# A change to a kernel

A Trainium2 kernel in Tile. Each change is traced through the code before it is run; then its result is given, and at the end why.

## The inputs

From the reference program:

~~~python
D_MODEL = 2048
BATCH = 1
SEQ = 256
DEPTH = 1
CHUNK = 64
HEAD_DIM = 128
MIX_WIDTH = D_MODEL
N_HEADS_FOX = MIX_WIDTH // (2 * HEAD_DIM)
N_HEADS_SB = MIX_WIDTH // (2 * HEAD_DIM)
WIDTH_FOX = N_HEADS_FOX * HEAD_DIM
WIDTH_SB = N_HEADS_SB * HEAD_DIM
IN_COLS = 3 * WIDTH_FOX + N_HEADS_FOX + 3 * WIDTH_SB
D_FF = ((8 * D_MODEL // 3 + 255) // 256) * 256
CONV_WIDTH = 3
Q_BLOCK = 128
EPS = 1e-6
kernel_name = "fox_stickbreak_hybrid_convffn"
_drawn_inputs = setup_inputs
def setup_inputs(seed: int = 0) -> dict:
    key = jax.random.key(seed)
    ks = jax.random.split(key, 14)
    nrm = jax.random.normal
    f32 = jnp.float32
    return {
        "x": nrm(ks[0], (BATCH, SEQ, D_MODEL), f32),
        "attn_norm": 1.0 + 0.02 * nrm(ks[1], (DEPTH, D_MODEL), f32),
        "w_in": nrm(ks[2], (DEPTH, D_MODEL, IN_COLS), f32) * D_MODEL ** -0.5,
        "b_forget": 3.0 + 0.5 * nrm(ks[3], (DEPTH, N_HEADS_FOX), f32),
        "q_norm": 1.0 + 0.02 * nrm(ks[4], (DEPTH, HEAD_DIM), f32),
        "k_norm": 1.0 + 0.02 * nrm(ks[5], (DEPTH, HEAD_DIM), f32),
        "out_norm_fox": 1.0 + 0.02 * nrm(ks[6], (DEPTH, WIDTH_FOX), f32),
        "out_norm_sb": 1.0 + 0.02 * nrm(ks[7], (DEPTH, WIDTH_SB), f32),
        "w_out": nrm(ks[8], (DEPTH, MIX_WIDTH, D_MODEL), f32) * MIX_WIDTH ** -0.5,
        "ffn_norm": 1.0 + 0.02 * nrm(ks[9], (DEPTH, D_MODEL), f32),
        "w_up": nrm(ks[10], (DEPTH, D_MODEL, 2 * D_FF), f32) * D_MODEL ** -0.5,
        "conv_w": nrm(ks[11], (DEPTH, CONV_WIDTH, 2 * D_FF), f32) * CONV_WIDTH ** -0.5,
        "conv_b": 0.02 * nrm(ks[12], (DEPTH, 2 * D_FF), f32),
        "w_down": nrm(ks[13], (DEPTH, D_FF, D_MODEL), f32) * D_FF ** -0.5,
    }
def setup_inputs(seed=0):
    import zlib
    import numpy as np
    out = dict(_drawn_inputs(seed))
    spreads = {}
    factors = {'q_norm': 6.291,
     'k_norm': 5.396,
     'out_norm_fox': 5.074,
     'out_norm_sb': 5.313,
     'ffn_norm': 4.844,
     'conv_b': 5.169}
    for name, (base, spread) in spreads.items():
        noise = np.random.default_rng([zlib.crc32(name.encode()), seed]).standard_normal(out[name].shape)
        drawn = base * np.exp(spread * noise) if base else spread * noise
        out[name] = __import__('jax').numpy.asarray(drawn.astype(out[name].dtype))
    for name, factor in factors.items():
        out[name] = (out[name] * factor).astype(out[name].dtype)
    return out
~~~

## The kernel

This version passes the check below. Lines that stand in the diff are not repeated here, as marked.

~~~python
# ... lines 1 to 3 stand in the diff
from concourse import mybir
from concourse._compat import with_exitstack
F32 = mybir.dt.float32
F32R = mybir.dt.float32r
AF = mybir.ActivationFunctionType
ALU = mybir.AluOpType
AX = mybir.AxisListType
P = 128
D = 2048
S = 256
NT = S // P
KT = D // P
HD = 128
NH = 8
WF = NH * HD
IN_COLS = 6 * WF + NH
DFF = 5632
NFT = DFF // P
# ... lines 22 to 30 stand in the diff
def hybrid_layer(
    ctx: ExitStack,
    tc: tile.TileContext,
    x: bass.AP,
    attn_norm: bass.AP,
    w_in: bass.AP,
    b_forget: bass.AP,
    q_norm: bass.AP,
    k_norm: bass.AP,
    out_norm_fox: bass.AP,
    out_norm_sb: bass.AP,
    w_out: bass.AP,
    ffn_norm: bass.AP,
    w_up: bass.AP,
    conv_w: bass.AP,
    conv_b: bass.AP,
    w_down: bass.AP,
    cst: bass.AP,
    out: bass.AP,
):
    nc = tc.nc
    act, dve = nc.scalar, nc.vector
    act.preload_act_table_set("natural_log_exp_and_others")
    xf = x.rearrange("b s d -> (b s) d")
    of = out.rearrange("b s d -> (b s) d")
    wi, wo, wu, wd = w_in[0], w_out[0], w_up[0], w_down[0]
    const = ctx.enter_context(tc.tile_pool(name="const", bufs=1))
    wpool = ctx.enter_context(tc.tile_pool(name="wpool", bufs=3))
    big = ctx.enter_context(tc.tile_pool(name="big", bufs=1))
    small = ctx.enter_context(tc.tile_pool(name="small", bufs=4))
    psa = ctx.enter_context(tc.tile_pool(name="psa", bufs=4, space=bass.MemoryType.PSUM))
# ... lines 62 to 97 stand in the diff
        u = small.tile([P, n], F32, name="rs_u", tag=f"rs_u{n}")
        dve.tensor_scalar(a, ss, scale, EPS, op0=ALU.mult, op1=ALU.add)
        act.activation(y, a, AF.Ln)
        act.activation(y, y, AF.Exp, scale=-0.5)
        dve.tensor_tensor(u, a, y, op=ALU.mult)
        dve.tensor_tensor(u, u, y, op=ALU.mult)
# ... lines 104 to 146 stand in the diff
        lo = wpool.tile([P, 2048], F32R, name="w_lo", tag="w_lo", bufs=2)
        n = a * b
        r3 = raw[:, :n].rearrange("p (a b) -> p a b", a=a)
        with tc.high_priority(offset=AHEAD):
            nc.sync.dma_start(r3, src)
            act.copy(hi[:, :n], raw[:, :n])
            dve.tensor_tensor(lo[:, :n], raw[:, :n], f32(hi[:, :n]), op=ALU.subtract)
        return (
            hi[:, :n].rearrange("p (a b) -> p a b", a=a),
            lo[:, :n].rearrange("p (a b) -> p a b", a=a),
# ... lines 157 to 167 stand in the diff
                lh = lhs(k + i)
                for t in range(NT):
                    lhi = lh[:, 0, t * P : (t + 1) * P]
                    llo = lh[:, 1, t * P : (t + 1) * P]
                    o = acc[t][:, :cols]
                    nc.tensor.matmul(o, lhi, hi[:, i, :], start=first, stop=False)
# ... lines 174 to 256 stand in the diff
            o = oT[group * NH + h]
            act.activation(o[:, 0, :], po, AF.Identity, scale=g[:, h : h + 1])
            dve.scalar_tensor_tensor(
                o[:, 1, :], po, g[:, h : h + 1], f32(o[:, 0, :]), op0=ALU.mult, op1=ALU.subtract
            )
            if h == 0:
                act.activation(ssq[group], po, AF.Square)
            else:
# ... lines 265 to 282 stand in the diff
            l = small.tile([P, NT], F32, name="l", tag="l")
            pr = tmp.tile([P, 3, P], F32, name="pr", tag="pr")
            p0, p1 = pr[:, 0, :], pr[:, 1:3, :].rearrange("p a b -> p (a b)")
            act.activation(p0, s0, AF.Exp, bias=nm[:, 0:1], accum_out=l[:, 0:1])
            act.activation(p1, s1, AF.Exp, bias=nm[:, 1:2], accum_out=l[:, 1:2])
            rl = small.tile([P, NT], F32, name="rl", tag="rl")
# ... lines 289 to 317 stand in the diff
            ps = psb.tile([P, 3, P], F32, name="ps_z", tag="s")
            z0, z1 = ps[:, 0:2, :].rearrange("p a b -> p (a b)"), ps[:, 2, :]
            zz = ps.rearrange("p a b -> p (a b)")
            mm = nc.tensor.matmul
            mm(z0, k[:, :P], q, start=True, stop=False)
            mm(z1, k[:, P:], q[:, P:], start=False, stop=False)
            mm(ps[:, 0, :], identR, maskS, start=False, stop=False)
            mm(z1, identR, maskS, start=False, stop=True)
            e = tmp.tile([P, 3 * P], F32, name="e", tag="pr")
# ... lines 327 to 390 stand in the diff
    for u in up:
        dve.memset(u[:, 0:2], 0.0)
    n_up = 0
    def convolved(ps, f):
        nonlocal n_up
        u = up[n_up % nu]
        n_up += 1
        t2 = ff.tile([P, S], F32, name="t2", tag="t2", bufs=3)
        act.copy(t2, ps[:, S:])
        dve.tensor_tensor(t2, ps[:, :S], t2, op=ALU.add)
        dve.tensor_tensor(u[:, 2:], t2, R, op=ALU.mult)
        a = ff.tile([P, S], F32, name="cv", tag="cv", bufs=6)
        act.activation(
            a, u[:, 2:], AF.Identity, scale=ccol[:, 2, f : f + 1], bias=ccol[:, 3, f : f + 1]
        )
        for w in range(2):
            dve.scalar_tensor_tensor(
# ... lines 408 to 434 stand in the diff
        for f in range(f_lo, f_hi, 2):
            gate = up_pair(f)
            val = up_pair(NFT + f)
            for j in range(2):
                sg = ff.tile([P, S], F32, name="sg", tag="sg")
                act.activation(sg, gate[j], AF.Silu)
                dve.tensor_tensor(sg, sg, val[j], op=ALU.mult)
                g2 = ff.tile([P, 2, S], F32R, name="g2", tag="g2", bufs=24)
                act.copy(g2[:, 0, :], sg)
                dve.tensor_tensor(g2[:, 1, :], sg, f32(g2[:, 0, :]), op=ALU.subtract)
                gT[f + j] = g2
        for c in range(4):
            acc = token_major(lambda k: gT[f_lo + k], wd, f_lo, f_hi - f_lo, 512 * c, 512)
            for t in range(NT):
                xs = xt[t][:, c * 512 : (c + 1) * 512]
                dve.tensor_tensor(xs, acc[t], xs, op=ALU.add)
                if n_part == len(FFN_PARTS) - 1:
                    nc.sync.dma_start(of[t * P : (t + 1) * P, c * 512 : (c + 1) * 512], xs)
def _constants():
    import numpy as np
    c = np.zeros((P, C_COLS), np.float32)
    i, j = np.arange(P)[:, None], np.arange(P)[None, :]
    c[:, C_ID : C_ID + P] = i == j
    c[:, C_TRI : C_TRI + P] = i <= j
    c[:, C_ONE : C_ONE + P] = 1.0
    c[:, C_NTRI : C_NTRI + P] = np.where(i >= j, -1.0, 0.0)
    c[:, C_NONE : C_NONE + P] = -1.0
# ... lines 462 to 468 stand in the diff
    r[:, R_01] = p < 16
    r[:, R_2] = np.where((p >= 16) & (p < 24), -1.0, 0.0)
    r[:, R_3] = np.where((p >= 24) & (p < 32), -1.0, 0.0)
    for h in range(NH):
        r[:, R_H + h] = (p % NH == h) & (p < 32)
    return c
_INS = [
    "x", "attn_norm", "w_in", "b_forget", "q_norm", "k_norm", "out_norm_fox", "out_norm_sb",
    "w_out", "ffn_norm", "w_up", "conv_w", "conv_b", "w_down",
]
_OUTS = [((1, S, D), "float32")]
def kernel(**inputs):
    import numpy as _np
    import concourse.bacc as _bacc
    import concourse.tile as _tile
    from concourse import mybir as _mybir
    from concourse.bass_utils import run_bass_kernel_spmd as _run
    nc = _bacc.Bacc("TRN2", target_bir_lowering=False, num_devices=1)
    given = {name: _np.ascontiguousarray(inputs[name]) for name in _INS}
    given["cst"] = _constants()
    arrays, args = {}, []
    for name, a in given.items():
        arrays[f"in_{name}_dram"] = a
        args.append(nc.dram_tensor(f"in_{name}_dram", a.shape, _mybir.dt.from_np(a.dtype), kind="ExternalInput").ap())
    for i, (shape, dtype) in enumerate(_OUTS):
        dt = _mybir.dt.from_np(_np.dtype(dtype))
        args.append(nc.dram_tensor(f"out_{i}_dram", shape, dt, kind="ExternalOutput").ap())
    with _tile.TileContext(nc) as tc:
        hybrid_layer(tc, *args)
    r = _run(nc, [arrays], core_ids=[0])
    got = tuple(r.results[0][f"out_{i}_dram"] for i in range(len(_OUTS)))
    return got[0]
~~~

## The check

Each version is built for the chip and then run in the instruction-level simulator with its race detector on. The run must end, and the outputs must be finite and agree with the reference within bounds. A version can fail by a data race, a semaphore race, a deadlock, NaN or inf, wrong values, a read of memory that it has not written, or a refusal by the build. The simulator fills memory that was never written with NaN and refuses most reads of bytes that still belong to an earlier tile. Tile gives a tile its slot at its first write; tiles of one tag take their slots in the order in which the code first writes them, while other ready work may be reordered; a deadlock over slots is found when the kernel is built. The race detector takes semaphore waits and drains, with what follows from them, as order. Queue order serves between TensorE's matmuls and transposes, except in the row-tile case below; on another engine it does not order a compute instruction's write after an earlier compute instruction's read, whatever the distance. It also counts as data races, when nothing orders them, two engines on one PSUM bank and 32-partition quadrant, reads included; two matmuls from different row tiles of one tiling mode into one bank and quadrant; and two Pool instructions in which different Q7 cores both read or both write the same 16 partitions, the cores being counted from each operand's start partition. A wait on an engine's compute instruction covers its earlier compute instructions. Most reads of SBUF or PSUM bytes last written under another tensor's name are refused, padding included.

## Change 1, to the kernel above

~~~diff
--- before.py
+++ after.py
@@ -1,3 +1,4 @@
+from collections import deque
 from contextlib import ExitStack
 import concourse.bass as bass
 import concourse.tile as tile
@@ -22,9 +23,12 @@
 EPS = 1e-6
 BIG = -1.0e30
 QSCALE = HD ** -0.5
-C_ID, C_TRI, C_ONE, C_NTRI, C_NONE, C_MF, C_MS, C_ROW = (P * i for i in range(8))
+C_ID, C_TRI, C_ONE = (P * i for i in range(3))
+C_ROW = 3 * P
 R_A, R_B, R_C, R_01, R_2, R_3, R_H = 0, 1, 2, 3, 4, 5, 6
-C_COLS = C_ROW + R_H + NH
+C_MF = C_ROW + R_H + NH
+C_MS, C_NTRI, C_NONE = (C_MF + P * i for i in range(1, 4))
+C_COLS = C_MF + 4 * P
 AHEAD = 200
 FFN_PARTS = [(0, 16), (16, 32), (32, 44)]
 @with_exitstack
@@ -62,36 +66,33 @@
     psb = ctx.enter_context(tc.tile_pool(name="psb", bufs=2, space=bass.MemoryType.PSUM))
     def f32(t):
         return t.bitcast(F32)
-    cs = const.tile([P, C_COLS], F32, name="cs")
-    nc.scalar.dma_start(cs[:, :P], cst[:, :P])
-    xt = [big.tile([P, D], F32, name=f"xt{t}") for t in range(NT)]
-    for c in range(4):
-        for t in range(NT):
-            nc.sync.dma_start(
-                xt[t][:, c * 512 : (c + 1) * 512],
-                xf[t * P : (t + 1) * P, c * 512 : (c + 1) * 512],
-            )
+    NC2 = 2 * NFT
+    cs = const.tile([P, C_MF], F32, name="cs")
     prow = const.tile([50, P], F32, name="prow")
-    for r, (src, n) in enumerate(
-        ((attn_norm, KT), (ffn_norm, KT), (out_norm_fox, NH), (out_norm_sb, NH), (q_norm, 1), (k_norm, 1))
-    ):
-        r0 = (0, KT, 2 * KT, 2 * KT + NH, 2 * KT + 2 * NH, 2 * KT + 2 * NH + 1)[r]
-        nc.scalar.dma_start(prow[r0 : r0 + n, :], src[0].rearrange("(n p) -> n p", p=P))
-    nc.scalar.dma_start(cs[:, P:], cst[:, P:])
+    crow = const.tile([NC2, 4, P], F32, name="crow")
     bf = const.tile([P, NH], F32, name="bf")
-    nc.scalar.dma_start(bf, b_forget.to_broadcast([P, NH]))
-    NC2 = 2 * NFT
-    crow = const.tile([NC2, 4, P], F32, name="crow")
-    nc.scalar.dma_start(crow[:, :3, :], conv_w[0].rearrange("w (n p) -> n w p", p=P))
-    nc.scalar.dma_start(crow[:, 3, :], conv_b[0].rearrange("(n p) -> n p", p=P))
+    x2 = big.tile([P, NT, D], F32, name="x2")
+    xt = [x2[:, t, :] for t in range(NT)]
+    nc.sync.dma_start(cs[:, :P], cst[:, :P])
+    nc.sync.dma_start(prow[:KT, :], attn_norm[0].rearrange("(n p) -> n p", p=P))
     ident = cs[:, C_ID : C_ID + P]
     tri = cs[:, C_TRI : C_TRI + P]
     tri_one = cs[:, C_TRI : C_TRI + 2 * P]
     ones = cs[:, C_ONE : C_ONE + P]
-    ntri = cs[:, C_NTRI : C_NTRI + P]
-    none = cs[:, C_NONE : C_NONE + P]
     def row(i):
         return cs[:, C_ROW + i : C_ROW + i + 1]
+    def load_parameters(masks):
+        r0 = KT
+        for src, n in (
+            (ffn_norm, KT), (out_norm_fox, NH), (out_norm_sb, NH), (q_norm, 1), (k_norm, 1)
+        ):
+            nc.scalar.dma_start(prow[r0 : r0 + n, :], src[0].rearrange("(n p) -> n p", p=P))
+            r0 += n
+        nc.scalar.dma_start(cs[:, P:], cst[:, P:C_MF])
+        nc.scalar.dma_start(masks, cst[:, C_MF:])
+        nc.scalar.dma_start(bf, b_forget.to_broadcast([P, NH]))
+        nc.scalar.dma_start(crow[:, :3, :], conv_w[0].rearrange("w (n p) -> n w p", p=P))
+        nc.scalar.dma_start(crow[:, 3, :], conv_b[0].rearrange("(n p) -> n p", p=P))
     def rsqrt(out_, ss, scale, n):
         a = small.tile([P, n], F32, name="rs_a", tag=f"rs_a{n}")
         y = small.tile([P, n], F32, name="rs_y", tag=f"rs_y{n}")
@@ -104,43 +105,58 @@
         dve.tensor_scalar(u, u, -0.5, 1.5, op0=ALU.mult, op1=ALU.add)
         dve.tensor_tensor(out_, y, u, op=ALU.mult)
     pcol = const.tile([P, 50], F32, name="pcol")
-    pp = psb.tile([P, 512], F32, name="pp", tag="t")
-    nc.tensor.transpose(pp[:, :50], prow, ident[:50, :50])
-    dve.tensor_copy(pcol, pp[:, :50])
-    g_attn, g_ffn = pcol[:, 0:KT], pcol[:, KT : 2 * KT]
+    ga = const.tile([P, KT], F32, name="ga")
+    g_ffn = pcol[:, KT : 2 * KT]
     g_fox, g_sb = pcol[:, 2 * KT : 2 * KT + NH], pcol[:, 2 * KT + NH : 2 * KT + 2 * NH]
     g_q, g_k = pcol[:, 48:49], pcol[:, 49:50]
+    def columns(dst, rows, n):
+        pp = psb.tile([P, 512], F32, name="pp", tag="t")
+        nc.tensor.transpose(pp[:, :n], rows, ident[:n, :n])
+        dve.tensor_copy(dst, pp[:, :n])
     hT = big.tile([P, KT, 2, S], F32R, name="hT")
-    def transposed_split(src, c, g):
-        for k2 in range(2):
-            ps = psb.tile([P, 2, S], F32, name="ps_x", tag="t")
-            for j in range(2):
-                k = 4 * c + 2 * k2 + j
-                for t in range(NT):
-                    nc.tensor.transpose(
-                        ps[:, j, t * P : (t + 1) * P], src[t][:, k * P : (k + 1) * P], ident
-                    )
-            for j in range(2):
-                k = 4 * c + 2 * k2 + j
-                act.activation(hT[:, k, 0, :], ps[:, j, :], AF.Identity, scale=g[:, k : k + 1])
-                dve.scalar_tensor_tensor(
-                    hT[:, k, 1, :], ps[:, j, :], g[:, k : k + 1], f32(hT[:, k, 0, :]),
-                    op0=ALU.mult, op1=ALU.subtract,
+    def transposed_split(k, g):
+        ps = psb.tile([P, 2, S], F32, name="ps_x", tag="t")
+        for j in range(2):
+            for t in range(NT):
+                nc.tensor.transpose(
+                    ps[:, j, t * P : (t + 1) * P], xt[t][:, (k + j) * P : (k + j + 1) * P], ident
                 )
-    for c in range(4):
-        transposed_split(xt, c, g_attn)
-    def sums_of_squares(src, ss, c):
+        for j in range(2):
+            i = k + j
+            act.activation(hT[:, i, 0, :], ps[:, j, :], AF.Identity, scale=g[:, i : i + 1])
+            dve.scalar_tensor_tensor(
+                hT[:, i, 1, :], ps[:, j, :], g[:, i : i + 1], f32(hT[:, i, 0, :]),
+                op0=ALU.mult, op1=ALU.subtract,
+            )
+    def sums_of_squares(ss, c):
         for t in range(NT):
-            junk = small.tile([P, 512], F32, name="junk", tag="junk", bufs=1)
-            act.activation(junk, src[t][:, c * 512 : (c + 1) * 512], AF.Square, accum_out=ss[:, t, c : c + 1])
-    ss1 = const.tile([P, NT, 4], F32, name="ss1")
-    for c in range(4):
-        sums_of_squares(xt, ss1, c)
-    rstd1 = const.tile([P, NT], F32, name="rstd1")
-    ssum = small.tile([P, NT], F32, name="ssum", tag="ssum")
-    dve.tensor_reduce(ssum, ss1, axis=AX.X, op=ALU.add)
-    rsqrt(rstd1, ssum, 1.0 / D, NT)
-    ccol = const.tile([P, 4, NC2], F32, name="ccol")
+            junk = tmp.tile([P, 512], F32, name="junk", tag="raw", bufs=4)
+            act.activation(junk, xt[t][:, c * 512 : (c + 1) * 512], AF.Square, accum_out=ss[:, t, c : c + 1])
+    def token_factors(ss, n):
+        rstd = const.tile([P, NT], F32, name=f"rstd{n}")
+        ssum = small.tile([P, NT], F32, name="ssum", tag="ssum")
+        dve.tensor_reduce(ssum, ss, axis=AX.X, op=ALU.add)
+        rsqrt(rstd, ssum, 1.0 / D, NT)
+        dg = []
+        for t in range(NT):
+            dg.append(small.tile([P, P], F32, name="dg", tag="dg", bufs=2))
+            dve.tensor_scalar(dg[t], ident, rstd[:, t : t + 1], None, op0=ALU.mult)
+        return rstd, dg
+    def in_every_partition(dg, n):
+        R = const.tile([P, S], F32, name=f"R{n}")
+        pr = psb.tile([P, S], F32, name="pr", tag="t")
+        for t in range(NT):
+            nc.tensor.matmul(pr[:, t * P : (t + 1) * P], ones, dg[t], start=t == 0, stop=t == NT - 1)
+        dve.tensor_copy(R, pr)
+        return R
+    waiting = deque()
+    def step():
+        for g in list(waiting)[:2]:
+            if next(g, g) is g:
+                waiting.remove(g)
+    def finish():
+        while waiting:
+            step()
     def weights(src, a, b):
         raw = wpool.tile([P, 2048], F32, name="w_raw", tag="w_raw")
         hi = wpool.tile([P, 2048], F32R, name="w_hi", tag="w_hi", bufs=2)
@@ -157,11 +173,12 @@
         )
     def rows_of(w, k0, n, c0, cols):
         return w[k0 * P : (k0 + n) * P, c0 : c0 + cols].rearrange("(k p) c -> p k c", p=P)
-    def token_major(lhs, w, k0, nk, c0, cols):
+    def token_major(lhs, w, k0, nk, c0, cols, pieces=None, before=None):
         acc = [psa.tile([P, 512], F32, name=f"acc{t}", tag="acc") for t in range(NT)]
         k = 0
-        while k < nk:
-            n = min(4, nk - k)
+        for n in pieces or [4] * (nk // 4):
+            if before:
+                before(k, n)
             hi, lo = weights(rows_of(w, k0 + k, n, c0, cols), n, cols)
             for i in range(n):
                 first, last = k + i == 0, k + i == nk - 1
@@ -174,83 +191,63 @@
                     nc.tensor.matmul(o, lhi, lo[:, i, :], start=False, stop=False)
                     nc.tensor.matmul(o, llo, hi[:, i, :], start=False, stop=last)
             k += n
+            step()
+        return acc
+    n_acc = 0
+    def feature_major(w, c0, spare):
+        nonlocal n_acc
+        acc = []
+        for j in range(2):
+            pool, tag = (psa, "acc") if n_acc % 3 or not spare else (psb, "s")
+            acc.append(pool.tile([P, 512], F32, name="pu", tag=tag))
+        n_acc += 1
+        for kh in range(2):
+            hi, lo = weights(rows_of(w, 8 * kh, 8, c0, 2 * P), 8, 2 * P)
+            for i in range(8):
+                k = 8 * kh + i
+                for j in range(2):
+                    fs = slice(j * P, (j + 1) * P)
+                    nc.tensor.matmul(
+                        acc[j], hi[:, i, fs], hT[:, k].rearrange("p a b -> p (a b)"),
+                        start=k == 0, stop=False,
+                    )
+                    nc.tensor.matmul(
+                        acc[j][:, S:], lo[:, i, fs], hT[:, k, 0, :], start=False, stop=k == KT - 1
+                    )
+            step()
         return acc
     with ExitStack() as actx:
         at = actx.enter_context(tc.tile_pool(name="at", bufs=1))
         tmp = actx.enter_context(tc.tile_pool(name="tmp", bufs=2))
-        identR = at.tile([P, P], F32R, name="identR")
-        maskF = at.tile([P, P], F32R, name="maskF")
-        maskS = at.tile([P, P], F32R, name="maskS")
-        dve.tensor_copy(identR, ident)
-        dve.tensor_copy(maskF, cs[:, C_MF : C_MF + P])
-        dve.tensor_copy(maskS, cs[:, C_MS : C_MS + P])
-        def project(c0, cols):
-            return token_major(lambda k: hT[:, k], wi, 0, KT, c0, cols)
+        def project(c0, cols, **kw):
+            return token_major(lambda k: hT[:, k], wi, 0, KT, c0, cols, **kw)
         def scaled(dst, ps, t):
             act.activation(dst, ps, AF.Identity, scale=rstd1[:, t : t + 1])
-        vA = at.tile([P, NT, WF], F32, name="vA")
-        lf = at.tile([P, NT, NH], F32, name="lf")
-        for j in range(3):
-            acc = project(2 * WF + 344 * j, 344)
-            n = 344 if j < 2 else 336
-            for t in range(NT):
-                scaled(vA[:, t, 344 * j : 344 * j + n], acc[t][:, :n], t)
-                if j == 2:
-                    dve.scalar_tensor_tensor(
-                        lf[:, t, :], acc[t][:, 336:344], rstd1[:, t : t + 1], bf,
-                        op0=ALU.mult, op1=ALU.add,
-                    )
-        la = tmp.tile([P, NT, NH], F32, name="la", tag="la")
-        act.activation(la, lf, AF.Abs)
-        act.activation(la, la, AF.Exp, scale=-1.0)
-        act.activation(la, la, AF.Ln, bias=1.0)
-        dve.scalar_tensor_tensor(lf, lf, 0.0, la, op0=ALU.min, op1=ALU.subtract)
-        lrep = tmp.tile([P, NT, 16, NH], F32, name="lrep", tag="t1", bufs=3)
-        for t in range(NT):
-            dve.tensor_copy(lrep[:, t], lf[:, t, :].unsqueeze(1).to_broadcast([P, 16, NH]))
-        pc = psb.tile([P, 512], F32, name="pc", tag="t")
-        l0 = lrep[:, 0].rearrange("p a b -> p (a b)")
-        l1 = lrep[:, 1].rearrange("p a b -> p (a b)")
-        nc.tensor.matmul(pc[:, :S], l0, tri_one, start=True, stop=False)
-        nc.tensor.matmul(pc[:, P:S], l1, tri, start=False, stop=True)
-        chi = at.tile([P, S], F32R, name="chi")
-        clo = tmp.tile([P, S], F32, name="clo", tag="t1", bufs=3)
-        act.copy(chi, pc[:, :S])
-        dve.tensor_tensor(clo, pc[:, :S], f32(chi), op=ALU.subtract)
-        cL = at.tile([P, S], F32R, name="cL")
-        cR = at.tile([P, S], F32, name="cR")
-        ct = tmp.tile([P, S], F32, name="ct", tag="t1", bufs=3)
-        dve.tensor_scalar(ct, clo, row(R_B), row(R_C), op0=ALU.mult, op1=ALU.add)
-        dve.scalar_tensor_tensor(cL, f32(chi), row(R_A), ct, op0=ALU.mult, op1=ALU.add)
-        ct2 = tmp.tile([P, S], F32, name="ct2", tag="t1", bufs=3)
-        dve.tensor_scalar(ct2, clo, row(R_3), row(R_01), op0=ALU.mult, op1=ALU.add)
-        dve.scalar_tensor_tensor(cR, f32(chi), row(R_2), ct2, op0=ALU.mult, op1=ALU.add)
         def to_heads(dst, rows, t, scale):
             ps = psb.tile([P, 4, P], F32, name="ps_h", tag="t")
             for h in range(4):
                 nc.tensor.transpose(ps[:, h, :], rows[:, h * HD : (h + 1) * HD], ident)
             act.activation(dst[:, :, t * P : (t + 1) * P], ps, AF.Identity, scale=scale)
-        gq = const.tile([P, 1], F32, name="gq")
-        dve.tensor_scalar(gq, g_q, QSCALE, None, op0=ALU.mult)
-        def fox_rows(c0, g, name):
-            dst = at.tile([P, 4, S], F32, name=name, tag="qk", bufs=4)
-            acc = project(c0, 512)
-            for t in range(NT):
-                raw = tmp.tile([P, 512], F32, name="raw", tag="raw", bufs=3)
+        def fox_rows(acc, dst, g):
+            rows = []
+            for t in range(NT):
+                raw = tmp.tile([P, 512], F32, name="raw", tag="raw", bufs=4)
                 scaled(raw, acc[t], t)
-                sq = tmp.tile([P, 512], F32, name="sq", tag="raw", bufs=3)
+                rows.append(raw)
+            for t in range(NT):
+                raw = rows[t]
+                r3 = raw.rearrange("p (h d) -> p h d", h=4)
+                sq = tmp.tile([P, 512], F32, name="sq", tag="raw", bufs=4)
                 dve.tensor_tensor(sq, raw, raw, op=ALU.mult)
                 ss = small.tile([P, 4], F32, name="ss", tag="ss")
                 dve.tensor_reduce(ss, sq.rearrange("p (h d) -> p h d", h=4), axis=AX.X, op=ALU.add)
                 r = small.tile([P, 4], F32, name="r", tag="r")
                 rsqrt(r, ss, 1.0 / HD, 4)
-                nrm = tmp.tile([P, 512], F32, name="nrm", tag="raw", bufs=3)
-                dve.tensor_tensor(
-                    nrm.rearrange("p (h d) -> p h d", h=4), raw.rearrange("p (h d) -> p h d", h=4),
-                    r.unsqueeze(2).to_broadcast([P, 4, HD]), op=ALU.mult,
-                )
-                to_heads(dst, nrm, t, g)
-            return dst
+                dve.tensor_tensor(r3, r3, r.unsqueeze(2).to_broadcast([P, 4, HD]), op=ALU.mult)
+            yield
+            for t in range(NT):
+                to_heads(dst, rows[t], t, g)
+                yield
         oT = [at.tile([P, 2, S], F32R, name=f"oT{h}") for h in range(2 * NH)]
         ssq = [at.tile([P, S], F32, name=f"ssq{i}") for i in range(2)]
         def attended(po, h, g, group):
@@ -265,18 +262,88 @@
                 sq = tmp.tile([P, S], F32, name="osq", tag="t1", bufs=3)
                 act.activation(sq, po, AF.Square)
                 dve.tensor_tensor(ssq[group], ssq[group], sq, op=ALU.add)
-        def fox_head(h, qT, kT):
+        xp = xf.rearrange("(t p) d -> p t d", p=P)
+        def opening(k, n):
+            nc.sync.dma_start(x2[:, :, k * P : (k + n) * P], xp[:, :, k * P : (k + n) * P])
+            if k == 0:
+                columns(ga, prow[:KT, :], KT)
+            for j in range(k, k + n, 2):
+                transposed_split(j, ga)
+        acc_q0 = project(0, 512, pieces=(2, 2, 4, 4, 4), before=opening)
+        masks = tmp.tile([P, 4 * P], F32, name="masks", tag="raw", bufs=4)
+        load_parameters(masks)
+        ss1 = const.tile([P, NT, 4], F32, name="ss1")
+        for c in range(4):
+            sums_of_squares(ss1, c)
+        rstd1, dg1 = token_factors(ss1, 1)
+        columns(pcol, prow, 50)
+        identR = at.tile([P, P], F32R, name="identR")
+        masksR = at.tile([P, 4 * P], F32R, name="masksR")
+        dve.tensor_copy(identR, ident)
+        dve.tensor_copy(masksR, masks)
+        maskF, maskS, ntri = masksR[:, :P], masksR[:, P : 2 * P], masksR[:, 2 * P :]
+        gq = const.tile([P, 1], F32, name="gq")
+        dve.tensor_scalar(gq, g_q, QSCALE, None, op0=ALU.mult)
+        def heads_tile(name):
+            return at.tile([P, 4, S], F32, name=name, tag="qk", bufs=4)
+        qT0 = heads_tile("qA0")
+        waiting.append(fox_rows(acc_q0, qT0, gq))
+        step()
+        vA = at.tile([P, NT, WF], F32, name="vA")
+        lf = at.tile([P, NT, NH], F32, name="lf")
+        for j in range(3):
+            acc = project(2 * WF + 344 * j, 344)
+            n = 344 if j < 2 else 336
+            for t in range(NT):
+                scaled(vA[:, t, 344 * j : 344 * j + n], acc[t][:, :n], t)
+                if j == 2:
+                    dve.scalar_tensor_tensor(
+                        lf[:, t, :], acc[t][:, 336:344], rstd1[:, t : t + 1], bf,
+                        op0=ALU.mult, op1=ALU.add,
+                    )
+        chi = at.tile([P, S], F32R, name="chi")
+        cL = at.tile([P, S], F32R, name="cL")
+        cR = at.tile([P, S], F32, name="cR")
+        def gates():
+            la = tmp.tile([P, NT, NH], F32, name="la", tag="la")
+            act.activation(la, lf, AF.Abs)
+            act.activation(la, la, AF.Exp, scale=-1.0)
+            act.activation(la, la, AF.Ln, bias=1.0)
+            dve.scalar_tensor_tensor(lf, lf, 0.0, la, op0=ALU.min, op1=ALU.subtract)
+            lrep = tmp.tile([P, NT, 16, NH], F32, name="lrep", tag="t1", bufs=3)
+            for t in range(NT):
+                dve.tensor_copy(lrep[:, t], lf[:, t, :].unsqueeze(1).to_broadcast([P, 16, NH]))
+            yield
+            pc = psb.tile([P, 512], F32, name="pc", tag="t")
+            l0 = lrep[:, 0].rearrange("p a b -> p (a b)")
+            l1 = lrep[:, 1].rearrange("p a b -> p (a b)")
+            nc.tensor.matmul(pc[:, :S], l0, tri_one, start=True, stop=False)
+            nc.tensor.matmul(pc[:, P:S], l1, tri, start=False, stop=True)
+            clo = tmp.tile([P, S], F32, name="clo", tag="t1", bufs=3)
+            act.copy(chi, pc[:, :S])
+            dve.tensor_tensor(clo, pc[:, :S], f32(chi), op=ALU.subtract)
+            ct = tmp.tile([P, S], F32, name="ct", tag="t1", bufs=3)
+            dve.tensor_scalar(ct, clo, row(R_B), row(R_C), op0=ALU.mult, op1=ALU.add)
+            dve.scalar_tensor_tensor(cL, f32(chi), row(R_A), ct, op0=ALU.mult, op1=ALU.add)
+            ct2 = tmp.tile([P, S], F32, name="ct2", tag="t1", bufs=3)
+            dve.tensor_scalar(ct2, clo, row(R_3), row(R_01), op0=ALU.mult, op1=ALU.add)
+            dve.scalar_tensor_tensor(cR, f32(chi), row(R_2), ct2, op0=ALU.mult, op1=ALU.add)
+        waiting.append(gates())
+        step()
+        def fox_head(h, qT, kT, first):
+            while any(g in waiting for g in first):
+                yield
             ps = psb.tile([P, 3, P], F32, name="ps_s", tag="s")
             q, k = qT[:, h % 4, :], kT[:, h % 4, :]
             cRh = tmp.tile([P, S], F32R, name="cRh", tag="t1", bufs=3)
             dve.tensor_scalar(cRh, cR, row(R_H + h), None, op0=ALU.mult)
             s0, s1 = ps[:, 0, :], ps[:, 1:3, :].rearrange("p a b -> p (a b)")
             nc.tensor.matmul(s0, q[:, :P], k[:, :P], start=True, stop=False)
+            nc.tensor.matmul(s1, q[:, P:], k, start=False, stop=False)
+            nc.tensor.matmul(s0, identR, maskF, start=False, stop=False)
+            nc.tensor.matmul(ps[:, 2, :], identR, maskF, start=False, stop=False)
             nc.tensor.matmul(s0, cL[:, :P], cRh[:, :P], start=False, stop=False)
-            nc.tensor.matmul(s0, identR, maskF, start=False, stop=False)
-            nc.tensor.matmul(s1, q[:, P:], k, start=False, stop=False)
-            nc.tensor.matmul(s1, cL[:, P:], cRh, start=False, stop=False)
-            nc.tensor.matmul(ps[:, 2, :], identR, maskF, start=False, stop=True)
+            nc.tensor.matmul(s1, cL[:, P:], cRh, start=False, stop=True)
             nm = small.tile([P, NT], F32, name="nm", tag="nm")
             dve.tensor_reduce(nm[:, 0:1], s0, axis=AX.X, op=ALU.max, negate=True)
             dve.tensor_reduce(nm[:, 1:2], s1, axis=AX.X, op=ALU.max, negate=True)
@@ -289,29 +356,44 @@
             dve.reciprocal(rl, l)
             dve.tensor_scalar(p0, p0, rl[:, 0:1], None, op0=ALU.mult)
             dve.tensor_scalar(p1, p1, rl[:, 1:2], None, op0=ALU.mult)
+            yield
             pt = psb.tile([P, 3, P], F32, name="ps_p", tag="s")
             for i in range(3):
                 nc.tensor.transpose(pt[:, i, :], pr[:, i, :], ident)
             pT = tmp.tile([P, 3, P], F32, name="pT", tag="pT")
             act.copy(pT, pt)
+            yield
             po = psb.tile([P, S], F32, name="ps_o", tag="t")
             hs = slice(h * HD, (h + 1) * HD)
             nc.tensor.matmul(po, vA[:, 0, hs], pT[:, 0:2, :].rearrange("p a b -> p (a b)"), start=True, stop=False)
             nc.tensor.matmul(po[:, P:], vA[:, 1, hs], pT[:, 2, :], start=False, stop=True)
             attended(po, h, g_fox, 0)
         for half in range(2):
-            qT = fox_rows(512 * half, gq, f"qA{half}")
-            kT = fox_rows(WF + 512 * half, g_k, f"kA{half}")
+            if half:
+                qT = heads_tile("qA1")
+                waiting.append(fox_rows(project(512, 512), qT, gq))
+                step()
+            else:
+                qT = qT0
+            kT = heads_tile(f"kA{half}")
+            waiting.append(fox_rows(project(WF + 512 * half, 512), kT, g_k))
+            step()
+            first = list(waiting)
             for h in range(4 * half, 4 * half + 4):
-                fox_head(h, qT, kT)
+                waiting.append(fox_head(h, qT, kT, first))
         B0 = 3 * WF + NH
-        def sb_rows(c0, scale, name):
-            dst = at.tile([P, 4, S], F32, name=name, tag="qk", bufs=4)
-            acc = project(c0, 512)
-            for t in range(NT):
-                raw = tmp.tile([P, 512], F32, name="raw", tag="raw", bufs=3)
-                scaled(raw, acc[t], t)
-                to_heads(dst, raw, t, scale)
+        R1 = in_every_partition(dg1, 1)
+        R1q = const.tile([P, S], F32, name="R1q")
+        dve.tensor_scalar(R1q, R1, QSCALE, None, op0=ALU.mult)
+        def sb_heads(c0, scale, name):
+            dst = heads_tile(name)
+            for i in range(0, 4, 2):
+                acc = feature_major(wi, c0 + i * P, False)
+                for j in range(2):
+                    t2 = tmp.tile([P, S], F32, name="t2", tag="t1", bufs=3)
+                    act.copy(t2, acc[j][:, S:])
+                    dve.tensor_tensor(t2, acc[j][:, :S], t2, op=ALU.add)
+                    dve.tensor_tensor(dst[:, i + j, :], t2, scale, op=ALU.mult)
             return dst
         def sb_head(h, qT, kT, v):
             q, k = qT[:, h % 4, :], kT[:, h % 4, :]
@@ -327,64 +409,69 @@
             act.activation(e, zz, AF.Abs)
             act.activation(e, e, AF.Exp, scale=-1.0)
             act.activation(e, e, AF.Ln, bias=1.0)
-            sp = tmp.tile([P, 3, P], F32, name="sp", tag="sp")
-            dve.scalar_tensor_tensor(
-                sp.rearrange("p a b -> p (a b)"), zz, 0.0, e, op0=ALU.max, op1=ALU.add
-            )
-            mm(z0, ntri, sp[:, 0:2, :].rearrange("p a b -> p (a b)"), start=False, stop=False, skip_group_check=True)
-            mm(ps[:, 1, :], none, sp[:, 2, :], start=False, stop=False, skip_group_check=True)
-            mm(z1, ntri, sp[:, 2, :], start=False, stop=True, skip_group_check=True)
+            sp = tmp.tile([P, 3 * P], F32, name="sp", tag="sp", bufs=1)
+            dve.scalar_tensor_tensor(sp, zz, 0.0, e, op0=ALU.max, op1=ALU.add)
+            sps = tmp.tile([P, 2, 3 * P], F32R, name="sps", tag="sps")
+            act.copy(sps[:, 0, :], sp)
+            dve.tensor_tensor(sps[:, 1, :], sp, f32(sps[:, 0, :]), op=ALU.subtract)
+            yield
+            for i in range(2):
+                s = sps[:, i, :]
+                mm(z0, ntri[:, :P], s[:, : 2 * P], start=False, stop=False, skip_group_check=True)
+                mm(ps[:, 1, :], ntri[:, P:], s[:, 2 * P :], start=False, stop=False, skip_group_check=True)
+                mm(z1, ntri[:, :P], s[:, 2 * P :], start=False, stop=i == 1, skip_group_check=True)
             w = tmp.tile([P, 3, P], F32, name="w", tag="pT")
             act.activation(w, ps, AF.Exp)
+            yield
             po = psb.tile([P, S], F32, name="ps_o", tag="t")
             hs = slice((h % 4) * HD, (h % 4 + 1) * HD)
             mm(po, v[:, 0, hs], w[:, 0:2, :].rearrange("p a b -> p (a b)"), start=True, stop=False)
             mm(po[:, P:], v[:, 1, hs], w[:, 2, :], start=False, stop=True)
             attended(po, h, g_sb, 1)
         for half in range(2):
-            qT = sb_rows(B0 + 512 * half, QSCALE, f"qB{half}")
-            kT = sb_rows(B0 + WF + 512 * half, 1.0, f"kB{half}")
-            v = at.tile([P, NT, 512], F32, name=f"vB{half}", tag="vB", bufs=2)
+            qT = sb_heads(B0 + 512 * half, R1q, f"qB{half}")
+            kT = sb_heads(B0 + WF + 512 * half, R1, f"kB{half}")
+            v = at.tile([P, NT, 512], F32, name=f"vB{half}", tag="vB", bufs=1)
             acc = project(B0 + 2 * WF + 512 * half, 512)
             for t in range(NT):
                 scaled(v[:, t, :], acc[t], t)
             for h in range(4 * half, 4 * half + 4):
-                sb_head(h, qT, kT, v)
+                waiting.append(sb_head(h, qT, kT, v))
         ss2 = const.tile([P, NT, 4], F32, name="ss2")
+        def next_rows(c):
+            for k in range(4 * c, 4 * c + 4, 2):
+                transposed_split(k, g_ffn)
+            yield
         for group in range(2):
             rg = const.tile([P, NT], F32, name=f"rg{group}")
-            pg = psb.tile([P, NT], F32, name="pg", tag="t")
-            for t in range(NT):
-                nc.tensor.matmul(
-                    pg[:, t : t + 1], ssq[group][:, t * P : (t + 1) * P], ones[:, 0:1],
-                    start=t == 0, stop=t == NT - 1,
-                )
-            rsqrt(rg, pg, 1.0 / WF, NT)
+            if group == 1:
+                finish()
             for c in range(4):
                 acc = token_major(lambda k: oT[group * NH + k], wo, group * NH, NH, 512 * c, 512)
+                if c == 0:
+                    pg = psb.tile([P, NT], F32, name="pg", tag="t")
+                    for t in range(NT):
+                        nc.tensor.matmul(
+                            pg[:, t : t + 1], ssq[group][:, t * P : (t + 1) * P], ones[:, 0:1],
+                            start=t == 0, stop=t == NT - 1,
+                        )
+                    rsqrt(rg, pg, 1.0 / WF, NT)
                 for t in range(NT):
                     xs = xt[t][:, c * 512 : (c + 1) * 512]
                     dve.scalar_tensor_tensor(
                         xs, acc[t], rg[:, t : t + 1], xs, op0=ALU.mult, op1=ALU.add
                     )
                 if group == 1:
-                    transposed_split(xt, c, g_ffn)
-                    sums_of_squares(xt, ss2, c)
-    rstd2 = const.tile([P, NT], F32, name="rstd2")
-    ssum2 = small.tile([P, NT], F32, name="ssum2", tag="ssum")
-    dve.tensor_reduce(ssum2, ss2, axis=AX.X, op=ALU.add)
-    rsqrt(rstd2, ssum2, 1.0 / D, NT)
-    R = const.tile([P, S], F32, name="R")
-    pr2 = psb.tile([P, S], F32, name="pr2", tag="t")
-    for t in range(NT):
-        dg = small.tile([P, P], F32, name="dg", tag="dg", bufs=2)
-        dve.tensor_scalar(dg, ident, rstd2[:, t : t + 1], None, op0=ALU.mult)
-        nc.tensor.matmul(pr2[:, t * P : (t + 1) * P], ones, dg, start=t == 0, stop=t == NT - 1)
-    dve.tensor_copy(R, pr2)
-    for i in range(4):
-        pc = psb.tile([P, 512], F32, name="pcc", tag="t")
-        nc.tensor.transpose(pc[:, :NC2], crow[:, i, :], ident[:NC2, :NC2])
-        dve.tensor_copy(ccol[:, i, :], pc[:, :NC2])
+                    sums_of_squares(ss2, c)
+                    waiting.append(next_rows(c))
+    rstd2, dg2 = token_factors(ss2, 2)
+    ccol = const.tile([P, 4, NC2], F32, name="ccol")
+    R = None
+    def convolution_parameters():
+        for i in range(4):
+            pc = psb.tile([P, 512], F32, name="pcc", tag="t")
+            nc.tensor.transpose(pc[:, :NC2], crow[:, i, :], ident[:NC2, :NC2])
+            dve.tensor_copy(ccol[:, i, :], pc[:, :NC2])
     ff = ctx.enter_context(tc.tile_pool(name="ff", bufs=2))
     nu = 6
     up = [ff.tile([P, 2 + S], F32, name=f"up{i}") for i in range(nu)]
@@ -408,27 +495,12 @@
                 a, u[:, w : w + S], ccol[:, w, f : f + 1], a, op0=ALU.mult, op1=ALU.add
             )
         return a
-    n_acc = 0
     def up_pair(f0):
-        nonlocal n_acc
-        acc = []
-        for j in range(2):
-            pool, tag = (psa, "acc") if n_acc % 3 else (psb, "s")
-            acc.append(pool.tile([P, 512], F32, name="pu", tag=tag))
-        n_acc += 1
-        for kh in range(2):
-            hi, lo = weights(rows_of(wu, 8 * kh, 8, f0 * P, 2 * P), 8, 2 * P)
-            for i in range(8):
-                k = 8 * kh + i
-                for j in range(2):
-                    fs = slice(j * P, (j + 1) * P)
-                    nc.tensor.matmul(
-                        acc[j], hi[:, i, fs], hT[:, k].rearrange("p a b -> p (a b)"),
-                        start=k == 0, stop=False,
-                    )
-                    nc.tensor.matmul(
-                        acc[j][:, S:], lo[:, i, fs], hT[:, k, 0, :], start=False, stop=k == KT - 1
-                    )
+        nonlocal R
+        acc = feature_major(wu, f0 * P, True)
+        if R is None:
+            R = in_every_partition(dg2, 2)
+            convolution_parameters()
         return [convolved(acc[j], f0 + j) for j in range(2)]
     gT = {}
     for n_part, (f_lo, f_hi) in enumerate(FFN_PARTS):
@@ -462,7 +534,7 @@
     c[:, C_MF : C_MF + P] = np.where(j > i, BIG, 0.0)
     c[:, C_MS : C_MS + P] = np.where(i >= j, BIG, 0.0)
     p = np.arange(P)
-    r = c[:, C_ROW:]
+    r = c[:, C_ROW:C_MF]
     r[:, R_A] = p < 8
     r[:, R_B] = (p >= 8) & (p < 16)
     r[:, R_C] = (p >= 16) & (p < 32)
~~~

### Trace

1. The hunks in order.
   - Constants: `C_MF = C_ROW + R_H + NH`; the masks and `C_NTRI`, `C_NONE` move behind the row columns.
   - Loads: `cs` shrinks to `[P, C_MF]`, both `xt` become views of `x2`, and the parameter DMAs move into `load_parameters(masks)`.
   - Prologue: `columns`, a new `transposed_split`, `token_factors`, `in_every_partition`, and the queue `waiting` with `step` and `finish`.
   - Projections: `token_major` gains `pieces`, `before` and a `step()` per piece; `feature_major` is shared.
   - Attention: `fox_rows`, `gates`, `fox_head`, `sb_head` become generators; tags `raw` (4), `qk` (4), `vB` (1), `sp` (1), `sps` (2), `masksR`.
   - Output projection and FFN: `next_rows`, late `R`, late `ccol`.

2. Constant columns. `C_ROW` = 384, `C_MF` = 384+6+8 = 398, `C_MS` = 526, `C_NTRI` = 654, `C_NONE` = 782, `C_COLS` = 910. `cst[:, C_MF:]` is 512 wide, as `masks` is. `masksR[:, 2 * P :]` holds NTRI then NONE, which matches `ntri[:, :P]` and `ntri[:, P:]`. `cs[:, P:]` and `cst[:, P:C_MF]` are both 270 wide. `tri_one` spans 128..383, still TRI then ONE. `r = c[:, C_ROW:C_MF]` has 14 columns. These agree.

3. Are parameter bytes written before they are read? `columns(ga, prow[:KT, :], KT)` reads rows 0..15 and `ident`, both loaded on sync before it. `load_parameters` fills rows 16..31, 32..39, 40..47, 48, 49, and `columns(pcol, prow, 50)` is traced after it. `ones`, `row(i)`, `bf`, `crow` are first read later still. Closed.

4. Opening projection. Pieces (2,2,4,4,4) sum to 16. `before(k, n)` loads columns k·128 to (k+n)·128 of both token tiles, then splits pairs: k=0 gives pair 0; k=2 pair 2; k=4 pairs 4 and 6; k=12 pairs 12 and 14. Each `hT[:, k]` is written before the matmuls of its piece. The first matmul of each `acc` alone has `start`. A piece of 2 uses 1024 of the 2048 weight columns, all of them written.

5. Tag `raw`, four slots: `masks`, eight `junk`, then two `raw` and two `sq` of q0. Can `masks` block? Its only reader is `dve.tensor_copy(masksR, masks)`, which needs nothing from the junk tiles, so the slot is freed. For q1 and k1 together: `rows` of q1 hold two slots when k1 begins, and q1's first `to_heads` is traced just before. At worst q1's second row, k1's two rows and one `sq` are live: four. That second row's transposes depend on no k1 tile either, so no cycle.

6. The queue by hand. Calls needed: `fox_rows` 4, `gates` 2, each head 3 once unblocked.
   - q0 gets 1 call, then finishes in the 12 vA steps. Gates get 1, then finish in the kA0 projection. k0 gets 1; f0..f3 are appended.
   - qA1 projection: k0 2, f0 blocked; k0 3; k0 ends and f0 1; f0 2 and f1 1. Extra step: f0 ends, f1 2.
   - kA1 projection: f1 ends, f2 1; f2 2, f3 1; f2 ends, f3 2; f3 ends, q1 1. Extra step: q1 2, k1 1.
   
   The q1 accumulators wait here while k1 takes two more: exactly the four `acc` slots, and q1's `scaled` is traced before the next projection. No cycle.

7. Does `qk` reuse meet late readers? qB0 takes over from qA0, whose readers f0..f3 have ended. In qB0: q1 3, k1 2; q1 ends, k1 3; k1 ends, f4 1; f4 2, f5 1. kA1's first write (k1 call 2) precedes qB0's first write, which follows two steps. In kB0: f4 ends, f5 2; f5 ends, f6 1; f6 2, f7 1; f6 ends, f7 2. The v projection ends f7. qB1 and kB1 follow over qA1 and kA1, all of whose readers are traced. Closed.

8. `vB` with one buffer. b0..b3 are appended after v of half 0. qB1's four steps end b0 and b1 and start b2, b3; kB1's first two steps end both. `scaled(v...)` of half 1 comes afterwards, so no reader of the old `v` is behind it.

9. Does group 0 read complete `oT[0..7]` and `ssq[0]`? f7 ended in step 7 above. Its eight steps then run b4..b7, needing six; `finish()` covers group 1 anyway.

10. Other slots with two heads in flight. Two `ps_z` fill tag `s`, and their Exp readers come before another `s` tile. Two `w` fill `pT` until part 3. Two `sps` match two buffers; `sp` is free after the subtract. `lrep` crosses a yield, but two of three `t1` slots remain and the gate matmuls free it. PSUM stays at 4+2+2 banks.

11. Arithmetic. On `ps` in `fox_head` only the first s0 matmul has `start`; the Trainium skill's PSUM page says it clears the bits over the bank, so `s1` then overwrites, and later terms add. The mask being earlier changes nothing where it is zero. `sps` hi and lo times the -1 and 0 of `ntri` rebuild the sum. `feature_major` puts hi·hi in the left half and hi·lo + lo·hi in the right; `t2` adds them, and R1 holds the token factor in every partition, since ones.T @ diag gives it. Both operands of each new `ntri` matmul are F32R, written by rounding copies. The one-PSUM-input rule for VectorE holds in `t2`.

12. Late work. next_rows(0..2) each run in the following `token_major`. next_rows(3) survives the attention pools' exit; it uses only `psb`, `hT`, `xt`, `g_ffn`. It runs in the `step()` after kh=0, before kh=1 reads k 12..15, while kh=0 reads only 0..7. `R` and `ccol` are made before the first `convolved`. `n_acc` enters the FFN at 8, which only shifts the pool alternation.

13. SBUF bytes per partition, 32-byte padded.
   - const: 1600+512+2048+32+224+64+32+32+32+1024+1024+32+64+32+1408+1024 = 9184.
   - wpool 24576+16384+16384 = 57344; big 16384+32768 = 49152; small 384+384+128+1024+640 = 2560.
   - at: 512+2048+8192+64+3072+32768+2048+16384+4096 = 69184.
   - tmp: 8192+128+3072+3072+3072+1536+6144 = 25216.
   
   The sum is 212640 against 224−16 KiB = 212992 on the Trainium skill's SBUF page, which writes "≈208". It fits by at most 352 bytes. Small constants that the builder itself reserves are not visible here; this remains the thinnest margin.

14. Weighing. No order, slot or value fault was found. The riskiest new access is kh=1's read of `hT` rows 12..15, closed by the `step()` between the halves; the riskiest limit is the thin SBUF margin. The forecast is a pass, with a build refusal for space as the main alternative.

Verdict before the run: it passes the check (chance of passing: 80 in 100).

### Result

The version passed the check.

## Why change 1 passed

A near version deadlocked:

~~~text
DeadlockException: Deadlock detected!
Tile ps_p_1860 (needed by I-1861, InstMatmult from kernel.py::362) is waiting for a slot of tag 's' of pool 'psb' (bufs=2); all of that tag's slots are held by pu_1820, pu_1821.
Tile w_hi_2460 (needed by I-2463, InstTensorCopy from kernel.py::168) is waiting for a slot of tag 'w_hi' (without tag= or offset=, a tile's tag is its name) of pool 'wpool' (bufs=2); all of that tag's slots are held by w_hi_2342, w_hi_2396.
[cut]
~~~

From that version to this one:

~~~diff
--- before.py
+++ after.py
@@ -195,9 +195,9 @@
         return acc
     n_acc = 0
-    def feature_major(w, c0):
+    def feature_major(w, c0, spare):
         nonlocal n_acc
         acc = []
         for j in range(2):
-            pool, tag = (psa, "acc") if n_acc % 3 else (psb, "s")
+            pool, tag = (psa, "acc") if n_acc % 3 or not spare else (psb, "s")
             acc.append(pool.tile([P, 512], F32, name="pu", tag=tag))
         n_acc += 1
@@ -389,5 +389,5 @@
             dst = heads_tile(name)
             for i in range(0, 4, 2):
-                acc = feature_major(wi, c0 + i * P)
+                acc = feature_major(wi, c0 + i * P, False)
                 for j in range(2):
                     t2 = tmp.tile([P, S], F32, name="t2", tag="t1", bufs=3)
@@ -498,5 +498,5 @@
     def up_pair(f0):
         nonlocal R
-        acc = feature_major(wu, f0 * P)
+        acc = feature_major(wu, f0 * P, True)
         if R is None:
             R = in_every_partition(dg2, 2)
~~~

The fragile place is a feature-major projection that runs attention steps while its accumulators are still open. The line that keeps it right is `if n_acc % 3 or not spare else (psb, "s")`, called with `False` from `sb_heads`: every `pu` there takes a `psa` slot.

The near version chose `psb` tag `s` whenever `n_acc % 3` was 0. Counting the queue, `n_acc` is 3 in the second half of kB0. Both `s` slots then go to `pu`, and the `step()` after kh=0 runs part 2 of f6, whose `ps_p` needs `s`. The message names exactly this pair: `ps_p_1860` waits, `pu_1820, pu_1821` hold.

The likely closing of the cycle: `pu` is freed only after `act.copy(t2, acc[j][:, S:])` and the `dve.tensor_tensor` add that follows it. `t2` has tag `t1`, and f6's `osq`, also `t1`, is written earlier in code order, in the step after kh=1. That `osq` needs `po`, `pT` and finally `ps_p`. The `w_hi_2460` line is likely weight prefetch stalled behind it.

The deciding rules, slot at first write and code order within a tag, come from the statement of the check; the message confirms the blocked slot. In the FFN `spare` is `True`, but only `next_rows(3)` is left, which uses tag `t`.

On a chip. No chip run of this version is shown, and a pass in the simulator leaves that open.

The trace in hindsight. The forecast was right, but no step examined the deciding choice: which PSUM tag `feature_major` takes while `step()` runs heads. Step 6's queue count and step 7's "f6 2, f7 1" supplied everything needed; step 12 saw only that `n_acc` "shifts the pool alternation".

One phrase is false. Step 11: "written by rounding copies"; the low half `sps[:, 1, :]` is written by `dve.tensor_tensor` with subtract. Step 12's list of what `next_rows(3)` uses also leaves out `ident`, which lies in `const` and so outlives the attention pools as well.

Step 13's total recounts to 212640 bytes, and the pass settles its open doubt about builder-reserved space. It also settles the slot questions of steps 5, 6, 8 and 10 for the build.

To carry over. When generator steps are interleaved inside a loop that holds accumulators open, list which tags the accumulators hold and which tags the steps can ask for, including the tag of the tile that evacuates the accumulators.
